# A change to a kernel

A Trainium2 kernel in Tile. Each change is traced through the code before it is run; then its result is given, and at the end why.

## The inputs

From the reference program:

~~~python
D_MODEL = 1024
BATCH = 1
SEQ = 256
DEPTH = 2
HEAD_DIM = 64
NA_HEADS = 8
NA_WIDTH = NA_HEADS * HEAD_DIM
GRID_W = 64
NA_KH_MAX = 8
NA_KW = 16
NA_QCOLS = 16
NA_KCOLS = NA_QCOLS + NA_KW
SW_HEADS = 8
SW_KV_HEADS = 2
SW_GROUP = SW_HEADS // SW_KV_HEADS
SW_WIDTH = SW_HEADS * HEAD_DIM
SW_KV_WIDTH = SW_KV_HEADS * HEAD_DIM
SW_WINDOW = 128
SW_BLOCK = 128
ROT_DIM = HEAD_DIM // 4
ROPE_THETA = 500000.0
OFF_QNA = NA_WIDTH
OFF_KNA = 2 * NA_WIDTH
OFF_VNA = 3 * NA_WIDTH
OFF_QSW = OFF_VNA + SW_WIDTH
OFF_KSW = OFF_QSW + SW_KV_WIDTH
OFF_VSW = OFF_KSW + SW_KV_WIDTH
N_BRANCHES = 2
PROJ_COLS = OFF_VSW + N_BRANCHES * D_MODEL
D_FF_DENSE = 2816
N_EXPERTS = 8
TOP_K = 2
D_FF_EXPERT = 3584
N_DENSE_LAYERS = (DEPTH + 1) // 2
N_MOE_LAYERS = DEPTH // 2
DEEPNORM_ALPHA = (2 * DEPTH) ** 0.25
DEEPNORM_BETA = (8 * DEPTH) ** -0.25
LN_EPS = 1e-5
NEG_INF = -1e30
kernel_name = "hybrid_natten_swa_moe_deepnorm"
~~~

The reference program's inputs, by name, type and shape:

~~~text
x: float32 [1, 256, 1024]
emb_ln_g: float32 [1024]
emb_ln_b: float32 [1024]
w_in: float32 [2, 1024, 4352]
b_gate: float32 [2, 2048]
na_rpb: float32 [2, 8, 15, 31]
sw_sink: float32 [2, 8]
w_branch_na: float32 [2, 512, 1024]
w_branch_sw: float32 [2, 512, 1024]
w_out: float32 [2, 1024, 1024]
ln1_g: float32 [2, 1024]
ln1_b: float32 [2, 1024]
ffn_w_gate: float32 [1, 1024, 2816]
ffn_w_up: float32 [1, 1024, 2816]
ffn_w_down: float32 [1, 2816, 1024]
moe_router: float32 [1, 1024, 8]
moe_w_gate: float32 [1, 8, 1024, 3584]
moe_w_up: float32 [1, 8, 1024, 3584]
moe_w_down: float32 [1, 8, 3584, 1024]
ln2_g: float32 [2, 1024]
ln2_b: float32 [2, 1024]
~~~

## The kernel

This version passes the check below.

~~~python
import math
from contextlib import ExitStack
import numpy as np
import concourse.bass as bass
import concourse.tile as tile
from concourse import mybir
from concourse.bass import ds
from concourse._compat import with_exitstack
F32 = mybir.dt.float32
F32R = mybir.dt.float32r
BF16 = mybir.dt.bfloat16
I32 = mybir.dt.int32
AF = mybir.ActivationFunctionType
OP = mybir.AluOpType
AX = mybir.AxisListType
S, D, DEPTH = 256, 1024, 2
KC = D // 128
HD = 64
NH = 8
GRID_W, NA_KW = 64, 16
PROJ = 4352
FD, FE, NE = 2816, 3584, 8
ALPHA = (2 * DEPTH) ** 0.25
EPS = 1e-5
NEG = -1e30
RPB_R, RPB_C = 15, 31
SLOTS = 128
C_COS, C_SIN, C_SWM, C_NAM, C_TRI, C_IOTA, C_ID, C_J, C_LOW, C_END = np.cumsum(
    [0, 16, 16, 512, 64, 128, 128, 128, 128, 64]).tolist()
def make_consts():
    c = np.zeros((128, C_END), np.float32)
    inv = np.float32(1.0) / (np.float32(500000.0) ** (np.arange(0, 16, 2, dtype=np.float32) / np.float32(16)))
    ang = np.arange(S, dtype=np.float32)[:, None] * inv[None, :].astype(np.float32)
    c[:, C_COS:C_SIN] = np.cos(ang).reshape(2, 128, 8).transpose(1, 0, 2).reshape(128, 16)
    c[:, C_SIN:C_SWM] = np.sin(ang).reshape(2, 128, 8).transpose(1, 0, 2).reshape(128, 16)
    q = np.arange(S)[:, None]
    k = np.arange(S)[None, :]
    m = np.where(np.abs(q - k) <= 128, 0.0, NEG).astype(np.float32)
    c[:, C_SWM:C_NAM] = m.reshape(2, 128, S).transpose(1, 0, 2).reshape(128, 512)
    qc = GRID_W - 1 - np.arange(128)[:, None] % GRID_W
    kc = np.arange(GRID_W)[None, :]
    st = np.clip(qc - NA_KW // 2, 0, GRID_W - NA_KW)
    c[:, C_NAM:C_TRI] = np.where((kc >= st) & (kc < st + NA_KW), 0.0, NEG)
    p = np.arange(128)
    c[:, C_TRI:C_IOTA] = (p[:, None] < p[None, :])
    c[:, C_IOTA:C_ID] = p[None, :] + 1
    c[:, C_ID:C_J] = np.eye(128)
    c[p, C_J + p + 63 - 2 * (p % 64)] = 1.0
    c[:, C_LOW:C_END] = (np.arange(8)[None, :] < np.arange(8)[:, None]).reshape(1, 64)
    return c
@with_exitstack
def tile_encoder(ctx: ExitStack, tc: tile.TileContext, x_in, emb_g, emb_b, w_in, b_gate, na_rpb, sw_sink,
                 w_bna, w_bsw, w_out, ln1_g, ln1_b, ffn_g, ffn_u, ffn_d, router, moe_g, moe_u, moe_d,
                 ln2_g, ln2_b, pcol_in, consts_in, out):
    nc = tc.nc
    pe, act, dve, pool = nc.tensor, nc.scalar, nc.vector, nc.gpsimd
    cp = ctx.enter_context(tc.tile_pool(name="consts", bufs=1))
    wp = ctx.enter_context(tc.tile_pool(name="weights", bufs=4))
    xp = ctx.enter_context(tc.tile_pool(name="xres", bufs=1))
    sp = ctx.enter_context(tc.tile_pool(name="small", bufs=4))
    pp = ctx.enter_context(tc.tile_pool(name="psum", bufs=4, space=bass.MemoryType.PSUM))
    def mm_bank():
        return pp.tile([128, 512], F32, tag="mm", name="mm")
    def acc_bank(i):
        return pp.tile([128, 512], F32, tag=f"a{i}", name=f"a{i}", bufs=1)
    flip = [0]
    def tr_bank():
        flip[0] ^= 1
        return acc_bank(2 + flip[0])
    def y_bank():
        flip[0] ^= 1
        return acc_bank(flip[0])
    xt = xp.tile([128, 2, D], F32, name="x")
    xsrc = x_in[0].rearrange("(t p) d -> p t d", p=128)
    nc.sync.dma_start(xt[:, 0], xsrc[:, 0])
    act.dma_start(xt[:, 1], xsrc[:, 1])
    cst = cp.tile([128, C_END], F32, name="cst")
    nc.sync.dma_start(cst, consts_in)
    pcol = cp.tile([128, 96], F32, name="pcol")
    act.dma_start(pcol, pcol_in)
    ident = cst[:, C_ID:C_J]
    rev = cst[:, C_J:C_LOW]
    tri = cst[:, C_TRI:C_IOTA]
    iota = cst[:, C_IOTA:C_ID]
    low = cst[:, C_LOW:C_END].rearrange("p (e f) -> p e f", e=NE)
    cos = cst[:, C_COS:C_SIN].rearrange("p (t f) -> p t f", t=2)
    sin = cst[:, C_SIN:C_SWM].rearrange("p (t f) -> p t f", t=2)
    swm = cst[:, C_SWM:C_NAM].rearrange("p (t k) -> p t k", t=2)
    nam = cst[:, C_NAM:C_TRI]
    sinks = cp.tile([128, DEPTH, NH], F32, name="sinks")
    pool.dma_start(sinks, sw_sink.rearrange("l h -> (l h)").partition_broadcast(128))
    revr = cp.tile([128, 128], F32R, name="revr")
    dve.tensor_copy(revr, rev)
    eps = cp.tile([128, 1], F32, name="eps")
    dve.memset(eps, EPS)
    hold = []
    def hold_back(n, a, v):
        hold[:] = [n, a.ins, v.ins]
    splitters = []
    extra = []
    turn = [0]
    only_extra = [None]
    def raw_tile(room=None):
        turn[0] += 1
        if room or (room is None and len(extra) > 1 and turn[0] % 8 < 4):
            return extra[0].tile([128, 2048], F32, tag="xraw", name="xraw")
        return wp.tile([128, 2048], F32, tag="raw", name="raw")
    def load_w(src, a, b):
        raw = raw_tile(only_extra[0])[:, :a * b].rearrange("p (a b) -> p a b", a=a)
        nc.sync.dma_start(raw, src)
        hi = wp.tile([128, 2048], F32R, tag="hi", name="hi")[:, :a * b].rearrange("p (a b) -> p a b", a=a)
        lo = wp.tile([128, 2048], F32R, tag="lo", name="lo")[:, :a * b].rearrange("p (a b) -> p a b", a=a)
        behind, after = hold and hold[0] <= 0, hold[1:]
        if hold:
            hold[0] -= 1
            if hold[0] < -8:
                hold.clear()
        with ExitStack() as es:
            if behind:
                es.enter_context(tc.issue_after(after[0]))
            act.activation(hi, raw, AF.Copy)
        with ExitStack() as es:
            if behind:
                es.enter_context(tc.issue_after(after[1]))
            (splitters.pop() if splitters else dve).tensor_sub(lo, raw, hi)
        return hi, lo
    def mm3(o, lh, ll, rh, rl, first, last):
        pe.matmul(o, lh, rh, start=first, stop=False)
        pe.matmul(o, lh, rl, start=False, stop=False)
        pe.matmul(o, ll, rh, start=False, stop=last)
    sq = []
    def ln_stats(v):
        st = sp.tile([128, 2, 6], F32, name="bnst")
        mv = sp.tile([128, 2], F32, name="bnmv")
        rs = sp.tile([128, 1], F32, name="bnrs")
        for i in range(2):
            dve.bn_stats(st[:, i], v[:, i * 512:(i + 1) * 512])
        dve.bn_aggr(mv, st)
        sq[:] = [act.activation(rs, mv[:, 1:2], AF.Sqrt, bias=eps)]
        dve.reciprocal(rs, rs)
        return mv[:, 0:1], rs
    def ln_norm(v):
        mean, rs = ln_stats(v)
        return sq[0], dve.tensor_scalar(v, v, mean, rs, op0=OP.subtract, op1=OP.mult)
    def bcast(v):
        g = xp.tile([128, D], F32, tag="gb", name="gb", bufs=1)
        pool.dma_start(g, v.partition_broadcast(128))
        return g
    def ln_apply(x, gsrc, bsrc, eng):
        g = bcast(gsrc)
        for t in range(2):
            eng.tensor_mul(x[:, t], x[:, t], g)
        b = bcast(bsrc)
        for t in range(2):
            eng.tensor_add(x[:, t], x[:, t], b)
    def ln_col(ln, c):
        return pcol[:, ln * 16 + c:ln * 16 + c + 1], pcol[:, ln * 16 + 8 + c:ln * 16 + 9 + c]
    def to_xT(x, ln, full=None):
        if full is None:
            hi = xp.tile([128, KC, S], F32R, tag="xTh", name="xTh")
            lo = xp.tile([128, KC, S], F32R, tag="xTl", name="xTl")
        for c2 in range(KC // 2):
            ps = mm_bank().rearrange("p (c s) -> p c s", c=2)
            for t in range(2):
                for i in range(2):
                    c = 2 * c2 + i
                    pe.transpose(ps[:, i, t * 128:(t + 1) * 128], x[:, t, c * 128:(c + 1) * 128], ident)
            if full is not None:
                f = full[:, 2 * c2:2 * c2 + 2]
            else:
                f = sp.tile([128, 2, S], F32, tag="xTf", name="xTf", bufs=2)
            for i in range(2):
                c = 2 * c2 + i
                g, b = ln_col(ln, c)
                if full is not None and i:
                    dve.tensor_scalar(f[:, i], ps[:, i], g, b, op0=OP.mult, op1=OP.add)
                else:
                    a = act.activation(f[:, i], ps[:, i], AF.Identity, bias=b, scale=g)
            if full is None:
                dve.tensor_copy(hi[:, 2 * c2:2 * c2 + 2], f)
                v = dve.tensor_sub(lo[:, 2 * c2:2 * c2 + 2], f, hi[:, 2 * c2:2 * c2 + 2])
        if full is None:
            hold_back(2, a, v)
            return hi, lo
    def residual(x, accs):
        for t in range(2):
            for n in range(2):
                sl = x[:, t, n * 512:(n + 1) * 512]
                dve.scalar_tensor_tensor(sl, sl, ALPHA, accs[2 * t + n], op0=OP.mult, op1=OP.add)
            a, v = ln_norm(x[:, t])
        hold_back(2, a, v)
    def mixer(l, xh, xl, x, mp, close_attention):
        ap = open_pool("att%d" % l, 1, "right")
        win = w_in[l].rearrange("(c p) n -> p c n", p=128)
        def proj_x(c0, n, evict):
            pss = [mm_bank() for _ in range(2)]
            for kh in range(2):
                wh, wl = load_w(win[:, kh * 4:kh * 4 + 4, c0:c0 + n], 4, n)
                for t in range(2):
                    for k in range(4):
                        c = kh * 4 + k
                        tk = slice(t * 128, (t + 1) * 128)
                        mm3(pss[t][:, :n], xh[:, c, tk], xl[:, c, tk], wh[:, k], wl[:, k], c == 0, c == 7)
            for t in range(2):
                evict(t, pss[t][:, :n])
        def proj_w(c0, evict):
            wh, wl = load_w(win[:, :, c0:c0 + 256], 8, 256)
            ps = mm_bank().rearrange("p (m s) -> p m s", m=2)
            for m in range(2):
                for c in range(KC):
                    cs = slice(m * 128, (m + 1) * 128)
                    mm3(ps[:, m], wh[:, c, cs], wl[:, c, cs], xh[:, c], xl[:, c], c == 0, c == 7)
            evict(ps)
        qksw = ap.tile([128, 2, 10, HD], F32, tag="qksw", name="qksw")
        vsw = ap.tile([128, 2, 2, HD], F32, name="vsw")
        vna = ap.tile([128, 2, NH, HD], F32, name="vna")
        qkT = ap.tile([128, 2, 4, S], F32, tag="qkT", name="qkT")
        qsT = ap.tile([128, 4, S], F32, name="qsT")
        ksT = ap.tile([128, 2, S], F32, name="ksT")
        gl = mp.tile([128, 16, S], F32, name="gl")
        def ev_kv(t, ps):
            act.activation(qksw[:, t, 8:10].rearrange("p h d -> p (h d)"), ps[:, :128], AF.Copy)
            act.activation(vsw[:, t].rearrange("p h d -> p (h d)"), ps[:, 128:256], AF.Copy)
        def ev_q(t, ps):
            act.activation(qksw[:, t, 0:8].rearrange("p h d -> p (h d)"), ps, AF.Copy, scale=0.125)
        proj_x(2048, 256, ev_kv)
        proj_x(1536, 512, ev_q)
        x1, x2 = qksw[:, :, :, 0:8], qksw[:, :, :, 8:16]
        cb = cos[:, :, None, :].to_broadcast([128, 2, 10, 8])
        sb = sin[:, :, None, :].to_broadcast([128, 2, 10, 8])
        rope = ap.tile([128, 3, 2, 10, 8], F32, tag="pt", name="rope", bufs=2)
        ra, rb, rc = (rope[:, i] for i in range(3))
        dve.tensor_mul(ra, x1, cb)
        dve.tensor_mul(rb, x2, sb)
        dve.tensor_mul(rc, x1, sb)
        dve.tensor_sub(x1, ra, rb)
        dve.tensor_mul(ra, x2, cb)
        dve.tensor_add(x2, ra, rc)
        kdup = ap.tile([128, 2, 2, 2, HD], F32, tag="pt", name="kdup", bufs=2)
        for i in range(2):
            dve.tensor_copy(kdup[:, :, :, i], qksw[:, :, 8:10])
        for c2 in range(3):
            ps = tr_bank().rearrange("p (c s) -> p c s", c=2)
            for i in range(2):
                for t in range(2):
                    ts = slice(t * 128, (t + 1) * 128)
                    src = qksw[:, t, 4 * c2 + 2 * i:4 * c2 + 2 * i + 2] if c2 < 2 else kdup[:, t, i]
                    pe.transpose(ps[:, i, ts], src.rearrange("p h d -> p (h d)"), ident)
            act.activation(qsT[:, 2 * c2:2 * c2 + 2] if c2 < 2 else ksT, ps, AF.Copy)
        def attend(c, qT, kT, v, sc, add, sink):
            nm = sp.tile([128, 4], F32, name="nm")
            src = []
            if add is None:
                nbh = ap.tile([128, 2, 2, S], F32R, tag="qksw", name="nbh")
            for i in range(2):
                pr = slice(i * 64, (i + 1) * 64)
                ps = mm_bank().rearrange("p (t s) -> p t s", t=2)
                if add is None:
                    nbl = sp.tile([128, 2, S], F32R, tag="xTf", name="nbl", bufs=2)
                    act.activation(nbh[:, i], sc[:, i], AF.Copy)
                    dve.tensor_sub(nbl, sc[:, i], nbh[:, i])
                    pe.matmul(ps, revr, nbh[:, i], start=True, stop=False)
                    pe.matmul(ps, revr, nbl, start=False, stop=False)
                for qt in range(2):
                    pe.matmul(ps[:, qt], qT[pr, qt * 128:(qt + 1) * 128], kT[pr], start=add is not None,
                              stop=add is not None or qt == 1)
                if add is None:
                    dve.reduce_max(nm[:, 2 * i:2 * i + 2], ps, axis=AX.X)
                    src += [ps[:, 0], ps[:, 1]]
                else:
                    dve.tensor_add(sc[:, i], ps, add)
            sc4 = sc.rearrange("p i t s -> p (i t) s")
            den = sp.tile([128, 4], F32, name="den")
            rec = sp.tile([128, 4], F32, name="rec")
            if add is not None:
                src = [sc4[:, j] for j in range(4)]
                dve.reduce_max(nm, sc4, axis=AX.X)
            if sink is not None:
                sk = sink.to_broadcast([128, 2, 2])
                dve.tensor_tensor(nm.rearrange("p (i t) -> p i t", i=2), nm.rearrange("p (i t) -> p i t", i=2), sk,
                                  op=OP.max)
            dve.tensor_scalar(nm, nm, -1.0, None, op0=OP.mult)
            for j in range(4):
                act.activation(sc4[:, j], src[j], AF.Exp, bias=nm[:, j:j + 1], accum_out=den[:, j:j + 1])
            if sink is not None:
                es = sp.tile([128, 4], F32, name="es")
                dve.tensor_tensor(es.rearrange("p (i t) -> p i t", i=2), nm.rearrange("p (i t) -> p i t", i=2), sk,
                                  op=OP.add)
                act.activation(es, es, AF.Exp)
                dve.tensor_add(den, den, es)
            dve.reciprocal(rec, den)
            dve.tensor_mul(sc4, sc4, rec[:, :, None].to_broadcast([128, 4, S]))
            yb = y_bank()[:, :S]
            pts = []
            for i in range(2):
                ps = tr_bank().rearrange("p (k s) -> p k s", k=2)
                for kc in range(2):
                    for qt in range(2):
                        pe.transpose(ps[:, kc, qt * 128:(qt + 1) * 128], sc[:, i, qt, kc * 128:(kc + 1) * 128], ident)
                pt = ap.tile([128, 2, S], F32, tag="pt", name="pt", bufs=2)
                act.activation(pt, ps, AF.Copy)
                pts.append(pt)
            for kc in range(2):
                for i in range(2):
                    pe.matmul(yb[i * 64:(i + 1) * 64], v(kc, i), pts[i][:, kc], start=kc == 0, stop=kc == 1)
            return yb
        def split_y(yb, yh, yl):
            act.activation(yh, yb, AF.Copy)
            dve.tensor_sub(yl, yb, yh)
        swh = mp.tile([128, 4, S], F32R, name="swh")
        swl = mp.tile([128, 4, S], F32R, name="swl")
        nah = mp.tile([128, 4, S], F32R, name="nah")
        nal = mp.tile([128, 4, S], F32R, name="nal")
        def sw_pair(c):
            sc = ap.tile([128, 2, 2, S], F32, tag="sc", name="sc", bufs=3)
            yb = attend(c, qsT[:, c], ksT[:, c // 2], lambda kc, i: vsw[:, kc, c // 2], sc, swm,
                        sinks[:, l, 2 * c:2 * c + 2, None])
            split_y(yb, swh[:, c], swl[:, c])
        def na_bias(c):
            sc = ap.tile([128, 2, 2, S], F32, tag="sc", name="nb", bufs=3)
            for qt in range(2):
                for r in range(2):
                    for i in range(2):
                        off = ((l * NH + 2 * c + i) * RPB_R + 7 - 2 * qt - r) * RPB_C + 15 - 63
                        src = bass.AP(tensor=na_rpb.tensor, offset=na_rpb.offset + off,
                                      ap=[[1, 64], [RPB_C, 4], [1, 64]])
                        pool.dma_start(sc[r * 64:(r + 1) * 64, i, qt].rearrange("p (k c) -> p k c", k=4), src)
            v = sc.rearrange("p i t (k c) -> p (i t k) c", k=4)
            pool.tensor_add(v, v, nam[:, None, :].to_broadcast([128, 16, 64]))
            return sc
        def na_pair(c, sc):
            yb = attend(c, qkT[:, 0, c], qkT[:, 1, c], lambda kc, i: vna[:, kc, 2 * c + i], sc, None, None)
            split_y(yb, nah[:, c], nal[:, c])
        nbs = {0: na_bias(0), 1: na_bias(1)}
        def ev_vna(t, ps):
            act.activation(vna[:, t].rearrange("p h d -> p (h d)"), ps, AF.Copy)
        sw_pair(0)
        proj_x(1024, 512, ev_vna)
        for c in range(4):
            if c:
                sw_pair(c)
            proj_w(c * 256, lambda ps, c=c: act.activation(
                qkT[:, c // 2, 2 * (c % 2):2 * (c % 2) + 2], ps, AF.Copy, scale=0.125 if c < 2 else 1.0))
        for j in range(8):
            if j % 2 == 0:
                c = j // 2
                na_pair(c, nbs.pop(c))
                if c < 2:
                    nbs[c + 2] = na_bias(c + 2)
            def ev_gate(ps, j=j):
                for m in range(2):
                    act.activation(gl[:, 2 * j + m], ps[:, m], AF.Identity,
                                   bias=pcol[:, 64 + l * 16 + 2 * j + m:65 + l * 16 + 2 * j + m])
            proj_w(2304 + j * 256, ev_gate)
        close_attention(ap)
        for i in range(2):
            sl = gl[:, 8 * i:8 * i + 8]
            act.activation(sl, sl, AF.Sigmoid)
        gl2 = gl.rearrange("p (b m) s -> p b m s", b=2)
        mh = xp.tile([128, KC, S], F32R, tag="xTh", name="mh")
        ml = xp.tile([128, KC, S], F32R, tag="xTl", name="ml")
        for n in range(2):
            ws = [load_w(wb[l].rearrange("(c p) n -> p c n", p=128)[:, :, n * 512:(n + 1) * 512], 4, 512)
                  for wb in (w_bna, w_bsw)]
            for mi in range(4):
                m = n * 4 + mi
                cs = slice(mi * 128, (mi + 1) * 128)
                ps = mm_bank().rearrange("p (b s) -> p b s", b=2)
                for b, (yh, yl) in enumerate(((nah, nal), (swh, swl))):
                    wh, wl = ws[b]
                    for c in range(4):
                        mm3(ps[:, b], wh[:, c, cs], wl[:, c, cs], yh[:, c], yl[:, c], c == 0, c == 3)
                tm = sp.tile([128, 2, S], F32, tag="xTf", name="tm", bufs=2)
                dve.tensor_mul(tm, ps, gl2[:, :, m])
                dve.tensor_add(tm[:, 0], tm[:, 0], tm[:, 1])
                act.activation(mh[:, m], tm[:, 0], AF.Copy)
                dve.tensor_sub(ml[:, m], tm[:, 0], mh[:, m])
        wo = w_out[l].rearrange("(c p) n -> p c n", p=128)
        wos = [[load_w(wo[:, kh * 4:kh * 4 + 4, n * 512:(n + 1) * 512], 4, 512) for kh in range(2)] for n in range(2)]
        accs = [acc_bank(i) for i in range(4)]
        for t in range(2):
            tk = slice(t * 128, (t + 1) * 128)
            for n in range(2):
                for c in range(KC):
                    wh, wl = wos[n][c // 4]
                    mm3(accs[2 * t + n], mh[:, c, tk], ml[:, c, tk], wh[:, c % 4], wl[:, c % 4], c == 0, c == 7)
        residual(x, accs)
    pools = {}
    def open_pool(name, bufs, side):
        es = ExitStack()
        p = es.enter_context(tc.tile_pool(name=name, bufs=bufs, side=side, reuse_waits="tile"))
        pools[name] = es
        return p
    def dense_ffn(x, xh, xl, fp):
        wg = ffn_g[0].rearrange("(c p) n -> p c n", p=128)
        wu = ffn_u[0].rearrange("(c p) n -> p c n", p=128)
        wd = ffn_d[0].rearrange("(c p) n -> p c n", p=128)
        accs = [acc_bank(i) for i in range(4)]
        NJ = FD // 256
        for j in range(NJ):
            gh, gl = load_w(wg[:, :, j * 256:(j + 1) * 256], 8, 256)
            uh, ul = load_w(wu[:, :, j * 256:(j + 1) * 256], 8, 256)
            hh = fp.tile([128, 2, S], F32R, name="hh", bufs=3)
            hl = fp.tile([128, 2, S], F32R, name="hl", bufs=3)
            for m in range(2):
                cs = slice(m * 128, (m + 1) * 128)
                ps = mm_bank().rearrange("p (b s) -> p b s", b=2)
                for b, (wh, wl) in enumerate(((gh, gl), (uh, ul))):
                    for c in range(KC):
                        mm3(ps[:, b], wh[:, c, cs], wl[:, c, cs], xh[:, c], xl[:, c], c == 0, c == 7)
                h = fp.tile([128, S], F32, name="h", bufs=3)
                act.activation(h, ps[:, 0], AF.Silu)
                dve.tensor_mul(h, h, ps[:, 1])
                act.activation(hh[:, m], h, AF.Copy)
                dve.tensor_sub(hl[:, m], h, hh[:, m])
            dh, dl = load_w(wd[:, 2 * j:2 * j + 2], 2, 1024)
            for t in range(2):
                tk = slice(t * 128, (t + 1) * 128)
                for n in range(2):
                    ns = slice(n * 512, (n + 1) * 512)
                    for m in range(2):
                        mm3(accs[2 * t + n], hh[:, m, tk], hl[:, m, tk], dh[:, m, ns], dl[:, m, ns],
                            j == 0 and m == 0, j == NJ - 1 and m == 1)
        residual(x, accs)
    for t in range(2):
        ln_norm(xt[:, t])
    xh, xl = to_xT(xt, 0)
    ln_apply(xt, emb_g, emb_b, pool)
    with tc.tile_pool(name="mix0", bufs=1) as mp:
        mixer(0, xh, xl, xt, mp, lambda ap: pools["att0"].close())
    xh, xl = to_xT(xt, 1)
    ln_apply(xt, ln1_g[0], ln1_b[0], pool)
    with tc.tile_pool(name="ffn0", bufs=1) as fp:
        dense_ffn(xt, xh, xl, fp)
    xh, xl = to_xT(xt, 2)
    ln_apply(xt, ln2_g[0], ln2_b[0], pool)
    def prefetch_room(ap):
        pools["att1"].close()
        extra.append(open_pool("wextra", 4, "right"))
        ctx.push(pools["wextra"])
    with tc.tile_pool(name="mix1", bufs=1, reuse_waits="tile") as mp:
        mixer(1, xh, xl, xt, mp, prefetch_room)
    ep = ctx.enter_context(tc.tile_pool(name="moe", bufs=1, reuse_waits="tile"))
    wr = ep.tile([128, KC, 32], F32, name="wr")
    pool.memset(wr, 0.0)
    pool.dma_start(wr[:, :, 0:NE], router[0].rearrange("(c p) e -> p c e", p=128))
    ones = ep.tile([128, 128], BF16, name="ones")
    pool.memset(ones, 1.0)
    trib = ep.tile([128, 128], BF16, name="trib")
    pool.tensor_copy(trib, tri)
    xth = ep.tile([128, 2, D], F32R, name="xth")
    xtl = ep.tile([128, 2, D], F32R, name="xtl")
    for t in range(2):
        act.activation(xth[:, t], xt[:, t], AF.Copy)
        pool.tensor_sub(xtl[:, t], xt[:, t], xth[:, t])
    xfull = xp.tile([128, KC, S], F32, tag="xTh", name="xfull")
    to_xT(xt, 3, full=xfull)
    ps = mm_bank()
    for c in range(KC):
        r = slice(32 * (c % 4), 32 * (c % 4) + 32)
        pe.matmul(ps[r, :S], wr[:, c], xfull[:, c], start=c < 4, stop=c >= 4)
    lgT = sp.tile([128, S], F32, tag="xTf", name="lgT", bufs=2)
    dve.tensor_copy(lgT, ps[:, :S])
    ps = tr_bank().rearrange("p (t g e) -> p t g e", t=4, g=4)
    for t in range(2):
        pe.transpose(ps[:, t].rearrange("p g e -> p (g e)"), lgT[:, t * 128:(t + 1) * 128], ident)
    lg = ep.tile([128, 2, NE], F32, name="lg")
    dve.tensor_reduce(lg, ps[:, 0:2, :, 0:NE].rearrange("p t g e -> p t e g"), axis=AX.X, op=OP.add)
    gt = sp.tile([128, 2, NE, NE], F32, tag="xTf", name="gt", bufs=2)
    eq = ep.tile([128, 2, NE, NE], F32, name="eq")
    this = lg[:, :, :, None].to_broadcast([128, 2, NE, NE])
    other = lg[:, :, None, :].to_broadcast([128, 2, NE, NE])
    dve.tensor_tensor(eq, other, this, op=OP.is_equal)
    dve.tensor_tensor(gt, other, this, op=OP.is_gt)
    dve.tensor_tensor(eq, eq, low[:, None].to_broadcast([128, 2, NE, NE]), op=OP.mult)
    dve.tensor_add(gt, gt, eq)
    rank = ep.tile([128, 2, NE], F32, name="rank")
    dve.tensor_reduce(rank, gt, axis=AX.X, op=OP.add)
    Ab = ep.tile([128, 2, NE], BF16, name="Ab")
    dve.tensor_scalar(Ab, rank, 1.5, None, op0=OP.is_lt)
    A = ep.tile([128, 2, NE], F32, name="A")
    dve.tensor_scalar(A, rank, 1.5, None, op0=OP.is_lt)
    ps = mm_bank()
    pe.matmul(ps[:, 0:8], trib, Ab[:, 0], start=True, stop=True)
    pe.matmul(ps[:, 8:16], ones, Ab[:, 0], start=True, stop=False)
    pe.matmul(ps[:, 8:16], trib, Ab[:, 1], start=False, stop=True)
    pe.matmul(ps[:, 16:24], ones, Ab[:, 0], start=True, stop=False)
    pe.matmul(ps[:, 16:24], ones, Ab[:, 1], start=False, stop=True)
    pos = ep.tile([128, 2, NE], F32, name="pos")
    dve.scalar_tensor_tensor(pos, ps[:, :16].rearrange("p (t e) -> p t e", t=2), 1.0, A, op0=OP.add, op1=OP.mult)
    cnt_f = ep.tile([128, NE], F32, name="cnt_f")
    hold_act = [act.activation(cnt_f, ps[:, 16:24], AF.Copy)]
    def route_weights():
        oh = [ep.tile([128, 2, NE], F32, name=f"oh{i}") for i in range(2)]
        v = [ep.tile([128, 2], F32, name=f"v{i}") for i in range(2)]
        tmp = ep.tile([128, 2, NE], F32, name="rt_tmp")
        for i in range(2):
            dve.tensor_scalar(oh[i], rank, float(i), None, op0=OP.is_equal)
            dve.tensor_mul(tmp, oh[i], lg)
            dve.reduce_sum(v[i], tmp, axis=AX.X)
        w1 = ep.tile([128, 2], F32, name="w1")
        e2 = v[1]
        dve.tensor_sub(e2, v[1], v[0])
        with tc.issue_after(hold_act[1].ins):
            act.activation(e2, e2, AF.Exp)
        dve.tensor_scalar(w1, e2, 1.0, None, op0=OP.add)
        dve.reciprocal(w1, w1)
        dve.tensor_mul(e2, e2, w1)
        comb = ep.tile([128, 2, NE], F32, name="comb")
        dve.tensor_mul(comb, oh[0], w1[:, :, None].to_broadcast([128, 2, NE]))
        dve.tensor_mul(tmp, oh[1], e2[:, :, None].to_broadcast([128, 2, NE]))
        dve.tensor_add(comb, comb, tmp)
        cmax = ep.tile([128, 1], F32, name="cmax")
        dve.reduce_max(cmax, cnt_f, axis=AX.X)
        cmi = ep.tile([128, 1], I32, name="cmi")
        dve.tensor_copy(cmi, cmax)
        return comb, cmi
    def gather(S_sel, n):
        gh = xp.tile([128, KC, 256], F32R, tag="xTh", name="geh")[:, :, :n]
        gl = xp.tile([128, KC, 256], F32R, tag="xTl", name="gel")[:, :, :n]
        for c2 in range(KC // 2):
            cs = slice(2 * c2, 2 * c2 + 2)
            ps = mm_bank().rearrange("p (c s) -> p c s", c=2)[:, :, :n]
            f = sp.tile([128, 2, S], F32, tag="xTf", name="gef", bufs=2)[:, :, :n]
            for i in range(2):
                c = 2 * c2 + i
                for k, src in enumerate((xth, xtl)):
                    for t in range(2):
                        pe.matmul(ps[:, i], src[:, t, c * 128:(c + 1) * 128], S_sel[:, t], start=k + t == 0,
                                  stop=k + t == 2)
                g, b = ln_col(3, c)
                a = act.activation(f[:, i], ps[:, i], AF.Identity, bias=b, scale=g)
            dve.tensor_copy(gh[:, cs], f)
            dve.tensor_sub(gl[:, cs], f, gh[:, cs])
        return gh, gl, a
    def select(S_sel, sl, pcols, base):
        for t in range(2):
            if base:
                v = dve.tensor_scalar(S_sel[:, t, sl], iota, float(base), pcols(t), op0=OP.add, op1=OP.is_equal)
            else:
                v = dve.tensor_scalar(S_sel[:, t, sl], iota, pcols(t), None, op0=OP.is_equal)
        return v
    NJ = FE // 512
    def expert_start(S_sel):
        ST = ep.tile([128, S], F32R, name="ST", bufs=2)
        ps = tr_bank()
        for t in range(2):
            pe.transpose(ps[:, t * 128:(t + 1) * 128], S_sel[:, t].bitcast(F32), ident)
        dve.tensor_copy(ST, ps[:, :S])
        return ST
    def gate_up(wg, wu, gh, gl, j):
        pss = []
        for w in (wg, wu):
            ps = mm_bank()
            for kh in range(2):
                wh, wl = load_w(w[:, kh * 4:kh * 4 + 4, j * 512:(j + 1) * 512], 4, 512)
                for k in range(4):
                    c = kh * 4 + k
                    mm3(ps, gh[:, c], gl[:, c], wh[:, k], wl[:, k], c == 0, c == 7)
            pss.append(ps)
        h = ep.tile([128, 512], F32, name="eh", bufs=2)
        act.activation(h, pss[0], AF.Silu)
        dve.tensor_mul(h, h, pss[1])
        return h
    def h_split(h):
        ps = tr_bank()
        for m in range(4):
            pe.transpose(ps[:, m * 128:(m + 1) * 128], h[:, m * 128:(m + 1) * 128], ident)
        hh = ep.tile([128, 512], F32R, tag="ehh", name="ehh", bufs=3)
        hl = ep.tile([128, 512], F32R, tag="ehl", name="ehl", bufs=3)
        act.activation(hh, ps, AF.Copy)
        dve.tensor_sub(hl, ps, hh)
        return hh, hl
    def down(wd, hh, hl, yb, j):
        for dhf in range(2):
            dh, dl = load_w(wd[:, 4 * j + 2 * dhf:4 * j + 2 * dhf + 2], 2, 1024)
            for k in range(2):
                m = 2 * dhf + k
                ms = slice(m * 128, (m + 1) * 128)
                for n in range(2):
                    ns = slice(n * 512, (n + 1) * 512)
                    mm3(yb[n], hh[:, ms], hl[:, ms], dh[:, k, ns], dl[:, k, ns],
                        j == 0 and m == 0, j == NJ - 1 and m == 3)
    def expert_end(ST, yb, ccols):
        ys = []
        for n in range(2):
            yh = ep.tile([128, 512], F32R, tag="ehh", name="yeh", bufs=3)
            yl = ep.tile([128, 512], F32R, tag="ehl", name="yel", bufs=3)
            act.activation(yh, yb[n], AF.Copy)
            dve.tensor_sub(yl, yb[n], yh)
            ys.append((yh, yl))
        for t in range(2):
            tk = slice(t * 128, (t + 1) * 128)
            for n in range(2):
                ns = slice(n * 512, (n + 1) * 512)
                ps = mm_bank()
                pe.matmul(ps, ST[:, tk], ys[n][0], start=True, stop=False)
                pe.matmul(ps, ST[:, tk], ys[n][1], start=False, stop=True)
                dve.scalar_tensor_tensor(xt[:, t, ns], ps, ccols(t), xt[:, t, ns], op0=OP.mult, op1=OP.add)
    mgv = moe_g[0].rearrange("e (c p) n -> p e c n", p=128)
    muv = moe_u[0].rearrange("e (c p) n -> p e c n", p=128)
    mdv = moe_d[0].rearrange("e (c p) n -> p e c n", p=128)
    def pair_start(pi):
        Sp = ep.tile([128, 2, 256], F32R, name="Sp", bufs=2)
        for i in range(2):
            e = 2 * pi + i
            v = select(Sp, slice(i * 128, (i + 1) * 128), lambda t: pos[:, t, e:e + 1], 0)
        gh, gl, a = gather(Sp, 256)
        if pi == 0:
            hold.clear()
            hold_act.append(a)
        return Sp, (gh, gl)
    extra.append(True)
    turn[0] = -1
    splitters[:] = [pool, pool, pool, dve]
    pair = pair_start(0)
    comb, cmi = route_weights()
    ln_apply(xt, ln1_g[1], ln1_b[1], pool)
    for t in range(2):
        pool.tensor_scalar(xt[:, t], xt[:, t], ALPHA, None, op0=OP.mult)
    late = None
    for e in range(NE):
        Sp, (gh, gl) = pair
        hs = slice(e % 2 * 128, e % 2 * 128 + 128)
        for j in range(NJ):
            h = gate_up(mgv[:, e], muv[:, e], gh[:, :, hs], gl[:, :, hs], j)
            if j == NJ - 1 and e % 2 and e + 1 < NE:
                pair = pair_start(e // 2 + 1)
            if late:
                late()
            if j == 0:
                ST = expert_start(Sp[:, :, hs])
                yb = [acc_bank(n) for n in range(2)]
            def late(e=e, j=j, h=h, ST=ST, yb=yb):
                hh, hl = h_split(h)
                down(mdv[:, e], hh, hl, yb, j)
                if j == NJ - 1:
                    expert_end(ST, yb, lambda t: comb[:, t, e:e + 1])
    late()
    gf = bcast(ln2_g[1])
    bf = raw_tile(False)[:, :D]
    pool.dma_start(bf, ln2_b[1].partition_broadcast(128))
    cnt = nc.values_load(cmi[0:1, 0:1], min_val=0, max_val=S)
    with tc.If(cnt > SLOTS):
        only_extra[0] = True
        with tc.For_i(0, NE, 1) as e:
            pe_col = ep.tile([128, 2, 1], F32, name="pe_col")
            ce_col = ep.tile([128, 2, 1], F32, name="ce_col")
            dve.tensor_copy(pe_col, pos[:, :, ds(e, 1)])
            dve.tensor_copy(ce_col, comb[:, :, ds(e, 1)])
            Sp = ep.tile([128, 2, 256], F32R, name="Sp", bufs=2)
            select(Sp, slice(0, 128), lambda t: pe_col[:, t], SLOTS)
            gh, gl, _ = gather(Sp[:, :, 0:128], 128)
            wg, wu, wd = (w[:, ds(e, 1)].rearrange("p e c n -> p (e c) n") for w in (mgv, muv, mdv))
            ST = expert_start(Sp[:, :, 0:128])
            yb = [acc_bank(n) for n in range(2)]
            for j in range(NJ):
                hh, hl = h_split(gate_up(wg, wu, gh, gl, j))
                down(wd, hh, hl, yb, j)
            expert_end(ST, yb, lambda t: ce_col[:, t])
    ov = out[0].rearrange("(t p) d -> p t d", p=128)
    for t in range(2):
        mean, rs = ln_stats(xt[:, t])
        for n in range(2):
            ns = slice(n * 512, (n + 1) * 512)
            v = xt[:, t, ns]
            dve.scalar_tensor_tensor(v, v, mean, gf[:, ns], op0=OP.subtract, op1=OP.mult)
            dve.scalar_tensor_tensor(v, v, rs, bf[:, ns], op0=OP.mult, op1=OP.add)
            nc.sync.dma_start(ov[:, t, ns], v)
_INS = ["x", "emb_ln_g", "emb_ln_b", "w_in", "b_gate", "na_rpb", "sw_sink", "w_branch_na", "w_branch_sw", "w_out",
        "ln1_g", "ln1_b", "ffn_w_gate", "ffn_w_up", "ffn_w_down", "moe_router", "moe_w_gate", "moe_w_up",
        "moe_w_down", "ln2_g", "ln2_b"]
_OUTS = [((1, S, D), "float32")]
def kernel(**inputs):
    import numpy as _np
    import concourse.bacc as _bacc
    import concourse.tile as _tile
    from concourse import mybir as _mybir
    from concourse.bass_utils import run_bass_kernel_spmd as _run
    nc = _bacc.Bacc("TRN2", target_bir_lowering=False, num_devices=1)
    arrays, args = {}, []
    cols = [inputs["emb_ln_g"], inputs["emb_ln_b"]]
    for w, l in (("ln1", 0), ("ln2", 0), ("ln1", 1)):
        cols += [inputs[w + "_g"][l], inputs[w + "_b"][l]]
    cols += [v for v in inputs["b_gate"]]
    laid = {"consts": make_consts(),
            "pcol": _np.ascontiguousarray(_np.concatenate([_np.asarray(v).reshape(-1, 128) for v in cols]).T)}
    for name in _INS + ["pcol", "consts"]:
        a = laid[name] if name in laid else _np.ascontiguousarray(inputs[name])
        arrays[f"in_{name}_dram"] = a
        args.append(nc.dram_tensor(f"in_{name}_dram", a.shape, _mybir.dt.from_np(a.dtype), kind="ExternalInput").ap())
    for i, (shape, dtype) in enumerate(_OUTS):
        dt = _mybir.dt.from_np(_np.dtype(dtype))
        args.append(nc.dram_tensor(f"out_{i}_dram", shape, dt, kind="ExternalOutput").ap())
    with _tile.TileContext(nc) as tc:
        tile_encoder(tc, *args)
    r = _run(nc, [arrays], core_ids=[0])
    return r.results[0]["out_0_dram"]
~~~

## The check

Each version is built for the chip and then run in the instruction-level simulator with its race detector on. The run must end, and the outputs must be finite and agree with the reference within bounds. A version can fail by a data race, a semaphore race, a deadlock, NaN or inf, wrong values, a read of memory that it has not written, or a refusal by the build. The simulator fills memory that was never written with NaN and refuses most reads of bytes that still belong to an earlier tile. Tile gives a tile its slot at its first write; tiles of one tag take their slots in the order in which the code first writes them, while other ready work may be reordered; a deadlock over slots is found when the kernel is built.

## Change 1, to the kernel above

~~~diff
--- before.py
+++ after.py
@@ -252,18 +252,21 @@
             src = []
             if add is None:
                 nbh = ap.tile([128, 2, 2, S], F32R, tag="qksw", name="nbh")
-            for i in range(2):
-                pr = slice(i * 64, (i + 1) * 64)
-                ps = mm_bank().rearrange("p (t s) -> p t s", t=2)
-                if add is None:
+            pss = [mm_bank().rearrange("p (t s) -> p t s", t=2) for _ in range(2)]
+            if add is None:
+                for i in range(2):
                     nbl = sp.tile([128, 2, S], F32R, tag="xTf", name="nbl", bufs=2)
                     act.activation(nbh[:, i], sc[:, i], AF.Copy)
                     dve.tensor_sub(nbl, sc[:, i], nbh[:, i])
-                    pe.matmul(ps, revr, nbh[:, i], start=True, stop=False)
-                    pe.matmul(ps, revr, nbl, start=False, stop=False)
-                for qt in range(2):
-                    pe.matmul(ps[:, qt], qT[pr, qt * 128:(qt + 1) * 128], kT[pr], start=add is not None,
+                    pe.matmul(pss[i], revr, nbh[:, i], start=True, stop=False)
+                    pe.matmul(pss[i], revr, nbl, start=False, stop=False)
+            for qt in range(2):
+                for i in range(2):
+                    pr = slice(i * 64, (i + 1) * 64)
+                    pe.matmul(pss[i][:, qt], qT[pr, qt * 128:(qt + 1) * 128], kT[pr], start=add is not None,
                               stop=add is not None or qt == 1)
+            for i in range(2):
+                ps = pss[i]
                 if add is None:
                     dve.reduce_max(nm[:, 2 * i:2 * i + 2], ps, axis=AX.X)
                     src += [ps[:, 0], ps[:, 1]]
@@ -518,7 +521,7 @@
     def gather(S_sel, n):
         gh = xp.tile([128, KC, 256], F32R, tag="xTh", name="geh")[:, :, :n]
         gl = xp.tile([128, KC, 256], F32R, tag="xTl", name="gel")[:, :, :n]
-        for c2 in range(KC // 2):
+        def step(c2):
             cs = slice(2 * c2, 2 * c2 + 2)
             ps = mm_bank().rearrange("p (c s) -> p c s", c=2)[:, :, :n]
             f = sp.tile([128, 2, S], F32, tag="xTf", name="gef", bufs=2)[:, :, :n]
@@ -532,7 +535,8 @@
                 a = act.activation(f[:, i], ps[:, i], AF.Identity, bias=b, scale=g)
             dve.tensor_copy(gh[:, cs], f)
             dve.tensor_sub(gl[:, cs], f, gh[:, cs])
-        return gh, gl, a
+            return a
+        return gh, gl, [lambda c2=c2: step(c2) for c2 in range(KC // 2)]
     def select(S_sel, sl, pcols, base):
         for t in range(2):
             if base:
@@ -566,12 +570,13 @@
         ps = tr_bank()
         for m in range(4):
             pe.transpose(ps[:, m * 128:(m + 1) * 128], h[:, m * 128:(m + 1) * 128], ident)
-        hh = ep.tile([128, 512], F32R, tag="ehh", name="ehh", bufs=3)
-        hl = ep.tile([128, 512], F32R, tag="ehl", name="ehl", bufs=3)
+        hh = ep.tile([128, 512], F32R, tag="ehh", name="ehh", bufs=2)
+        hl = ep.tile([128, 512], F32R, tag="ehl", name="ehl", bufs=2)
         act.activation(hh, ps, AF.Copy)
         dve.tensor_sub(hl, ps, hh)
         return hh, hl
-    def down(wd, hh, hl, yb, j):
+    def down(wd, hh, hl, yb, j, between=()):
+        between = list(between)
         for dhf in range(2):
             dh, dl = load_w(wd[:, 4 * j + 2 * dhf:4 * j + 2 * dhf + 2], 2, 1024)
             for k in range(2):
@@ -581,21 +586,23 @@
                     ns = slice(n * 512, (n + 1) * 512)
                     mm3(yb[n], hh[:, ms], hl[:, ms], dh[:, k, ns], dl[:, k, ns],
                         j == 0 and m == 0, j == NJ - 1 and m == 3)
-    def expert_end(ST, yb, ccols):
-        ys = []
+                if between:
+                    between.pop(0)()
+    def expert_out(yb):
+        yh = ep.tile([128, 2, 512], F32R, name="yeh")
+        yl = xp.tile([128, 2, 512], F32R, tag="gb", name="yel", bufs=1)
         for n in range(2):
-            yh = ep.tile([128, 512], F32R, tag="ehh", name="yeh", bufs=3)
-            yl = ep.tile([128, 512], F32R, tag="ehl", name="yel", bufs=3)
-            act.activation(yh, yb[n], AF.Copy)
-            dve.tensor_sub(yl, yb[n], yh)
-            ys.append((yh, yl))
+            act.activation(yh[:, n], yb[n], AF.Copy)
+            dve.tensor_sub(yl[:, n], yb[n], yh[:, n])
+        return yh, yl
+    def expert_end(ST, ys, ccols):
         for t in range(2):
             tk = slice(t * 128, (t + 1) * 128)
             for n in range(2):
                 ns = slice(n * 512, (n + 1) * 512)
                 ps = mm_bank()
-                pe.matmul(ps, ST[:, tk], ys[n][0], start=True, stop=False)
-                pe.matmul(ps, ST[:, tk], ys[n][1], start=False, stop=True)
+                pe.matmul(ps, ST[:, tk], ys[0][:, n], start=True, stop=False)
+                pe.matmul(ps, ST[:, tk], ys[1][:, n], start=False, stop=True)
                 dve.scalar_tensor_tensor(xt[:, t, ns], ps, ccols(t), xt[:, t, ns], op0=OP.mult, op1=OP.add)
     mgv = moe_g[0].rearrange("e (c p) n -> p e c n", p=128)
     muv = moe_u[0].rearrange("e (c p) n -> p e c n", p=128)
@@ -605,38 +612,45 @@
         for i in range(2):
             e = 2 * pi + i
             v = select(Sp, slice(i * 128, (i + 1) * 128), lambda t: pos[:, t, e:e + 1], 0)
-        gh, gl, a = gather(Sp, 256)
-        if pi == 0:
-            hold.clear()
-            hold_act.append(a)
-        return Sp, (gh, gl)
+        gh, gl, steps = gather(Sp, 256)
+        return Sp, (gh, gl), steps
     extra.append(True)
     turn[0] = -1
     splitters[:] = [pool, pool, pool, dve]
     pair = pair_start(0)
+    for step in pair[2]:
+        hold_act[1:] = [step()]
+    hold.clear()
     comb, cmi = route_weights()
     ln_apply(xt, ln1_g[1], ln1_b[1], pool)
     for t in range(2):
         pool.tensor_scalar(xt[:, t], xt[:, t], ALPHA, None, op0=OP.mult)
     late = None
+    ends = []
     for e in range(NE):
-        Sp, (gh, gl) = pair
+        Sp, (gh, gl), _ = pair
         hs = slice(e % 2 * 128, e % 2 * 128 + 128)
         for j in range(NJ):
             h = gate_up(mgv[:, e], muv[:, e], gh[:, :, hs], gl[:, :, hs], j)
+            steps = []
             if j == NJ - 1 and e % 2 and e + 1 < NE:
                 pair = pair_start(e // 2 + 1)
+                steps = pair[2]
             if late:
-                late()
+                late(steps)
+            if j == 1 and ends:
+                ends.pop()()
             if j == 0:
                 ST = expert_start(Sp[:, :, hs])
                 yb = [acc_bank(n) for n in range(2)]
-            def late(e=e, j=j, h=h, ST=ST, yb=yb):
+            def late(between, e=e, j=j, h=h, ST=ST, yb=yb):
                 hh, hl = h_split(h)
-                down(mdv[:, e], hh, hl, yb, j)
+                down(mdv[:, e], hh, hl, yb, j, between)
                 if j == NJ - 1:
-                    expert_end(ST, yb, lambda t: comb[:, t, e:e + 1])
-    late()
+                    ys = expert_out(yb)
+                    ends.append(lambda: expert_end(ST, ys, lambda t: comb[:, t, e:e + 1]))
+    late([])
+    ends.pop()()
     gf = bcast(ln2_g[1])
     bf = raw_tile(False)[:, :D]
     pool.dma_start(bf, ln2_b[1].partition_broadcast(128))
@@ -650,14 +664,16 @@
             dve.tensor_copy(ce_col, comb[:, :, ds(e, 1)])
             Sp = ep.tile([128, 2, 256], F32R, name="Sp", bufs=2)
             select(Sp, slice(0, 128), lambda t: pe_col[:, t], SLOTS)
-            gh, gl, _ = gather(Sp[:, :, 0:128], 128)
+            gh, gl, steps = gather(Sp[:, :, 0:128], 128)
+            for step in steps:
+                step()
             wg, wu, wd = (w[:, ds(e, 1)].rearrange("p e c n -> p (e c) n") for w in (mgv, muv, mdv))
             ST = expert_start(Sp[:, :, 0:128])
             yb = [acc_bank(n) for n in range(2)]
             for j in range(NJ):
                 hh, hl = h_split(gate_up(wg, wu, gh, gl, j))
                 down(wd, hh, hl, yb, j)
-            expert_end(ST, yb, lambda t: ce_col[:, t])
+            expert_end(ST, expert_out(yb), lambda t: ce_col[:, t])
     ov = out[0].rearrange("(t p) d -> p t d", p=128)
     for t in range(2):
         mean, rs = ln_stats(xt[:, t])
~~~

### Trace

1. The hunks, in diff order.
 - `attend`: both `mm` banks are allocated up front. The bias matmuls come first, then q·k with `qt` outside and `i` inside, then the DVE reads. It touches tags `mm`, `qksw`, `xTf`.
 - `gather`: the `c2` body becomes `step(c2)`, and four lambdas are returned. Tags `xTh`, `xTl`, `xTf`, `mm`.
 - `h_split`: `ehh` and `ehl` go from bufs=3 to bufs=2.
 - `down`: takes `between` and pops one callable after each `k`.
 - `expert_out`: new. `yh` is [128,2,512] in `ep` under its own tag; `yl` is [128,2,512] in `xp`, tag `gb`, bufs=1.
 - `expert_end`: takes `ys`, reads `ys[0][:, n]` and `ys[1][:, n]`.
 - `pair_start` and the main loop: steps are passed to `late`, and `expert_end` is deferred through `ends` to `j == 1` of the next expert.
 - Overflow branch: runs the steps at once, then `expert_end(ST, expert_out(yb), ...)`.

2. `attend`, PSUM. The pool holds `mm` ×4 and `a0`..`a3` ×1, 8 banks in all. Two `mm` tiles are live per call, as before on the NA path, where `src` keeps both. Could a `start` spoil a neighbour? On the SW path each q·k is a complete group: `start=True, stop=True` on 256 columns. The `qt=1` start clears bits of the bank, not data, and nothing accumulates onto `qt=0` afterwards. On the NA path the revr pair covers all 512 columns of `pss[i]` with `start=True` once, and the q·k products follow with `start=False`; bits are set on all columns, so they add. The Trainium skill's PSUM page gives exactly this rule for `first_mm` and the bits. The two row halves (`pr` 0–63 and 64–127) now alternate, but `i=0` writes only `pss[0]` and `i=1` only `pss[1]`, so different row tiles go to different banks.

3. `attend`, `nbl`. Two `xTf` slots, two `nbl` tiles; each is read by its own matmul in the same trip. `nbh[:, i]` is written before it is read. `ps = pss[i]` in the last loop restores the name used by `reduce_max`, `src` and `tensor_add`.

4. `gather` steps: are all four run before the new `gh` is read? With NJ = 3584/512 = 7, the pair for experts 2,3 starts at e=1, j=6. `late(steps)` is then the body for j=5. `down` has 2×2 = 4 trips of `k`, each popping one callable, hence all four `c2` run. `gate_up` for e=2, j=0 follows. Pair 0 is run explicitly, the branch too. The last such start is e=5; e=7 fails `e + 1 < NE`.

5. Does overwriting `xTh` (one slot) in the steps hurt old readers? The last readers of the old `gh` are the `gate_up` calls of e=1 up to j=6, all written before `late(steps)`. The steps sit between `mm3` groups on `yb` in a0 and a1, while their own output goes to an `mm` bank; no group is cut. Steps touch `xTf` (2 slots), each `f` consumed within its step.

6. `hold_act[1:] = [step()]` ends holding the last activation, which `route_weights` reads as `hold_act[1].ins`. `hold.clear()` runs before any further `load_w`.

7. `ehh`/`ehl` with 2 slots: `h_split` allocates one of each per j, and `down` reads it in the same `late`. Two are enough. Space: four tensors' worth goes from 3+3 slots of 2048 B to 2+2, minus 4096 B; `yeh` adds 2×512×4 = 4096 B. The `gb` tag was 1024×4 = 4096 B and `yel` is 4096 B. No net growth.

8. Deferred end, by hand. At e=1, j=0: `gate_up`, then `late` for (0,6), which runs `expert_out` on the old a0/a1 and appends to `ends`; then `expert_start` writes ST(1), and new a0/a1 tiles are taken. At j=1: `late` for (1,0), then `ends.pop()()` reads ST(0), `ys`. ST has bufs=2, and ST(2) is first written at e=2, j=0, after the pop. `e`, `ST`, `yb` are default arguments of `late`, so the inner lambdas bind expert 0. After the loop, `late([])` gives (7,6) and the last `ends.pop()()` runs it. `yeh` and `yel` of e=1 are first written at e=2, j=0, after the e=0 end read theirs. All orderly.

9. The `gb` slot in time. `ln_apply(xt, ln1_g[1], ln1_b[1], pool)` takes it twice; its last reader is the pool add. Then `yel` for e=0..7 uses it in turn, each read before the next write. Then `gf = bcast(ln2_g[1])` takes it by DMA, following the last `expert_end`. So far nothing is stuck.

10. What happens to `gf` next? Its readers are `dve.scalar_tensor_tensor(v, v, mean, gf[:, ns], ...)` in the final loop, after `with tc.If(cnt > SLOTS)`. Inside that block the code now runs `expert_end(ST, expert_out(yb), ...)`, and `expert_out` does `xp.tile([128, 2, 512], F32R, tag="gb", name="yel", bufs=1)` with first write `dve.tensor_sub(yl[:, n], yb[n], yh[:, n])`. The single `gb` slot belongs to `gf` until its last reader. That reader lies after the If, and the block is scheduled as one unit that nothing outside can enter. Thus the write in the block needs the release of `gf`, and that release needs an instruction after the block. Does a runtime count at or below 128 avoid it? No: the block is scheduled at build whatever `cnt` is. Could `gf` be written after the block instead? `bcast` is called before the If, and tiles of one tag are first written in code order, so `gf` holds the slot first.

11. Cross-check with the old code: its `yel` lived under `ehl` in `ep`, with no live holder across the If, and `bf` comes from `raw_tile(False)` while `only_extra[0] = True` keeps the block's loads off tag `raw`. Thus the old block touched neither tile held across it; the new one touches `gb`.

12. Other operands: `act.activation(yh[:, n], yb[n], ...)` and `tensor_sub` with one PSUM input and one SBUF input are legal, and `ys` tiles are F32R like ST. `yh` and `yl` are fully written for n=0,1 before `expert_end` reads.

13. Weighing: the attend reorder, steps and deferral close by their own lines. The slot cycle over `gb` between `gf` and the branch's `yel` is certain on every schedule and is met while the kernel is built, before any value exists. The forecast is a deadlock over that slot.

Verdict before the run: it deadlocks (chance of passing: 4 in 100).

### Result

The version deadlocked.

~~~text
DeadlockException: Deadlock detected!
Tile yel_13866 (needed by I-12926, BassTileConditionalBlock from kernel.py::658) is waiting for a slot of tag 'gb' of pool 'xres' (bufs=1); all of that tag's slots are held by gb_12908.
If the tiles on a line above must be live at the same time, raise bufs= for their tag or give some of them another tag.
  line 711, in kernel: with _tile.TileContext(nc) as tc:
~~~

## Trying a fix

Step 10 found this fault. The message's gb_12908 is gf, which holds the one slot of tag gb (bufs=1) across the If; yel_13866 is the branch's yel, needed by I-12926, the conditional block. The repair tried here takes gf only after the block.

~~~diff
--- before.py
+++ after.py
@@ -652,5 +652,4 @@
     late([])
     ends.pop()()
-    gf = bcast(ln2_g[1])
     bf = raw_tile(False)[:, :D]
     pool.dma_start(bf, ln2_b[1].partition_broadcast(128))
@@ -675,4 +674,5 @@
                 down(wd, hh, hl, yb, j)
             expert_end(ST, expert_out(yb), lambda t: ce_col[:, t])
+    gf = bcast(ln2_g[1])
     ov = out[0].rearrange("(t p) d -> p t d", p=128)
     for t in range(2):
~~~

The last yel before the If is released by matmuls that precede it, and the branch's yel is read and released inside the block. Then gf takes the slot, with its readers following. No space or slot count changes, and bf stays on tag raw, which the branch avoids. The remaining risk is a second fault that the build's deadlock hid, in the deferred ends or the slot reuse inside the loop; both close when read by hand. Chance of passing: 90 in 100.

The patched version passed the check.

The run confirms that with `gf` taken after the `tc.If` block the build finishes and the outputs agree with the reference; the patched version was not run on a chip. The patch cures the fault for the check and keeps every other edit of change 1. It gives up the load of `gf` ahead of the block, so that load can no longer overlap it. Another tag for `yel` would be another place to mend, with its room unproven.

## Why change 1 failed

The rule that decides the case is that a conditional block is scheduled as one unit: a slot that the block needs cannot wait for a reader that itself depends on the block, as `gf`'s readers do through `xt`. That comes from how Tile treats `If`. The message fits it: it names the conditional block as the waiter and `gf`'s tile as the holder of the only slot. In the kernel before change 1 `gf` also lived across the block in `gb`, but `yel` used tag `ehl` in `ep`, so nothing in the block asked for `gb`.

On a chip. The build stops while the instructions are being ordered, so no program exists and nothing reaches a chip.

The trace in hindsight. The forecast was right, by the right cause. Step 10 decided it: holder, block and later reader. Step 11 named the protection in the earlier kernel. Recounted: 4 `step` calls per pair, 4096 B removed from `ehh`/`ehl` and 4096 B added by `yeh`, `yel` equal to the 4096 B of `gb`. The patched version keeps the edits weighed in steps 2 to 9 and passes with them together; none of them was run alone.

To carry over. When a change gives a tile inside a `tc.If` block a tag that is also used outside it, count the tiles of that tag first written before the block and read after it. If the slots that they leave are fewer than the block must hold at once, and those later reads depend on the block, as `gf`'s do here through `xt`, the build deadlocks, even if the branch is never taken; with bufs=1 one such tile is enough.
